# A change to a kernel

A Trainium2 kernel in raw Bass. Each change is traced through the code before it is run; then its result is given, and at the end why.

## The inputs

From the reference program:

~~~python
D_MODEL = 1024
BATCH = 1
SEQ = 256
DEPTH = 2
GRID_W = 64
CTX_LEN = 256
EPS = 1e-6
N_BRANCH = 4
MIX_W = D_MODEL // 4
ML_HEADS = 4
ML_W = MIX_W
ML_DH = ML_W // ML_HEADS
ML_CHUNK = 64
ML_CONV = 3
ML_STATE_COLS = 3 * ML_W + 4 * ML_HEADS
ML_COLS = ML_STATE_COLS + ML_W
GM_GROUPS = 4
GM_CHUNK = 128
GM_W = MIX_W
GM_DG = GM_W // GM_GROUPS
CV_W = MIX_W
CV_K = 31
FT_GROUPS = 4
FT_W = MIX_W
FT_DG = FT_W // FT_GROUPS
GM_OFF = ML_COLS
CV_OFF = GM_OFF + 2 * GM_W
FT_OFF = CV_OFF + 2 * CV_W
GATE_OFF = FT_OFF + FT_W
IN_COLS = GATE_OFF + N_BRANCH * D_MODEL
PEER_HEADS = 8
PEER_TOPK = 16
N_KEYS = 128
N_EXPERTS = N_KEYS * N_KEYS
PEER_DQ = 256
PEER_DK_HALF = PEER_DQ // 2
PEER_BLOCK = 128
N_MIXERS = 2
HEAD_DIM = 128
GDN_HEADS = D_MODEL // HEAD_DIM
GDN_CONV = 4
GDN_CHUNK = 64
NSA_Q_HEADS = D_MODEL // HEAD_DIM
NSA_KV_HEADS = NSA_Q_HEADS // 4
CMP_LEN = 32
CMP_STRIDE = 16
SLC_BLOCK = 64
SLC_TOPK = 16
WINDOW = 512
NSA_Q_BLOCK = 64
MEM_TOKENS = 256
MEM_HEADS = 4
def setup_inputs(seed=0):
    out = dict(first_inputs(seed))
    for name, value in second_inputs(seed + 1).items():
        if name != "x":
            out[name + "_2"] = value
    return out
def setup_inputs(seed=0):
    import zlib
    import numpy as np
    out = dict(_drawn_inputs(seed))
    spreads = {}
    factors = {'norm1_g': 4.612,
     'norm2_g': 4.021,
     'ml_conv_b': 46.9,
     'ml_norm_g': 8.0,
     'gm_ln_g': 8.0,
     'gm_ln_b': 8.0,
     'gm_b_s': 8.0,
     'cv_dw_b': 6.868,
     'cv_ln_g': 8.0,
     'cv_ln_b': 8.0,
     'rel_bias_2': 3.03,
     'norm_mix_w_2': 3.091,
     'norm_ffn_w_2': 2.884,
     'final_norm_w_2': 8.287,
     'mem_norm_w_2': 8.0,
     'gdn_norm_w_2': 5.701,
     'nsa_cmp_pos_k_2': 21.455,
     'nsa_cmp_pos_v_2': 23.211,
     'ffn_conv_b_2': 4.271}
    for name, (base, spread) in spreads.items():
        noise = np.random.default_rng([zlib.crc32(name.encode()), seed]).standard_normal(out[name].shape)
        drawn = base * np.exp(spread * noise) if base else spread * noise
        out[name] = jnp.asarray(drawn.astype(out[name].dtype))
    for name, factor in factors.items():
        out[name] = (out[name] * factor).astype(out[name].dtype)
    return out
~~~

## The kernel

This version passes the check below. Parts that the changes do not touch are left out, as marked.

~~~python
import numpy as np
from contextlib import ExitStack, contextmanager
import concourse.bass as bass
from concourse import mybir
F32 = mybir.dt.float32
U32 = mybir.dt.uint32
F32R = mybir.dt.float32r
ALU = mybir.AluOpType
ACT = mybir.ActivationFunctionType
AX = mybir.AxisListType
ds = bass.ds
P = 128
D = 1024
KD = D // P
# ... lines 15 to 20 left out
MIX = D // 4
# ... lines 22 to 43 left out
def stage(K, *names):
# ... lines 45 to 51 left out
        def _(pool):
            pool.sem_clear(range(retired[0].num, retired[-1].num + 1))
# ... lines 54 to 57 left out
class Chain:
    def __init__(self, engine, sem):
        self.engine, self.sem, self.count = engine, sem, 0
    def __call__(self, instruction):
        self.count += 1
        instruction.then_inc(self.sem, 1)
        self.engine.wait_ge(self.sem, self.count)
def load(K, *pairs, fill=()):
    with stage(K, "loaded") as (block, loaded):
        @block.sync
        def _(sp):
            for dst, src in pairs:
                sp.dma_start(dst, src).then_inc(loaded, 16)
            sp.wait_ge(loaded, 16 * len(pairs))
        @block.vector
        def _(dve):
            for dst, value in fill:
                dve.memset(dst, value)
def is_pair(acts):
    return type(acts) is tuple
# ... lines 78 to 91 left out
def project(K, weights, k_tiles, acts, jobs, width=256, ring=3, engine="scalar", lo_on="gpsimd", extra=(), buffers=None, ahead=0):
# ... lines 93 to 106 left out
    names = ["psum_ready", "psum_free", "step", "hi_ready", "lo_ready", "follow_step", "followed", "extra_in"] + [f"weights{r}" for r in range(ring)]
    K.uid += 1
    with ExitStack() as mem:
        held = buffers or Ring(K, mem, k_tiles, width, ring, split)
        wt, halves = held.wt, held.halves
        first = 1 if ahead and split else 0
        block, ready, free, step, hi_ready, lo_ready, follow_step, followed, extra_in, *loaded = mem.enter_context(stage(K, *names))
        def loads_of(n):
            return n // ring + (0 if n % ring < ahead else 1)
        @block.sync
        def _(sp):
            for n, (c0, cw, _b, _w, _e, _o) in enumerate(parts):
                if n < ahead:
# ... lines 120 to 133 left out
        def _(pe):
            for i, (n, o, w, t) in enumerate(items):
# ... lines 136 to 139 left out
                else:
                    if n >= ahead:
# ... lines 142 to 146 left out
                for k in range(k_tiles):
                    if t is None:
# ... lines 149 to 155 left out
        def split_hi(act, n):
            cw = parts[n][1]
            if n >= ahead:
# ... lines 159 to 162 left out
        def split_lo(dve, n):
            cw = parts[n][1]
            dve.wait_ge(hi_ready, n + 1 - first)
            dve.tensor_tensor(halves[1][:, n % 2, :, 0:cw], wt[:, n % ring, :, 0:cw],
                              halves[0][:, n % 2, :, 0:cw].bitcast(F32), ALU.subtract).then_inc(lo_ready, 1)
# ... lines 168 to 170 left out
        def follow_parts(dve):
            chain = Chain(dve, follow_step)
            if lo_on == "vector" and not first:
                split_lo(dve, 0)
            for n in range(len(parts)):
                if lo_on == "vector" and n + 1 < len(parts):
                    split_lo(dve, n + 1)
# ... lines 178 to 182 left out
        def split_lo_parts(pool):
            for n in range(first, len(parts)):
                split_lo(pool, n)
# ... lines 186 to 190 left out
        def program(split_part, evacuates):
            def run(eng):
                chain = Chain(eng, step) if evacuates else None
                if split and not first:
                    split_part(eng, 0)
                for n in range(len(parts)):
# ... lines 197 to 200 left out
                    for i in of_part[n]:
                        _n, o, w, t = items[i]
                        eng.wait_ge(ready, i + 1)
                        if i and engine == "vector":
                            eng.wait_ge(free, i)
                        if t is None:
# ... lines 207 to 216 left out
        block.scalar(program(split_hi, engine == "scalar"))
# ... lines 218 to 221 left out
        else:
            block.vector(program(split_lo, engine == "vector"))
def transpose(K, groups):
    nc = K.nc
    with stage(K, "turned", "free_even", "free_odd") as (block, turned, free_even, free_odd):
# ... lines 227 to 232 left out
        def _(pe):
            for i, (ins, out) in enumerate(groups):
                if i >= NB:
                    pe.wait_ge(frees[i % 2], i // 2 - 1)
                for j, a in enumerate(ins):
                    p = a.shape[0]
                    last = pe.transpose(bank(i)[:, j, :], a, K.ident[0:p, 0:p])
                last.then_inc(turned, 1)
        @block.scalar
        def _(act):
            for i in range(0, len(groups), 2):
                act.wait_ge(turned, i + 1)
                act.activation(groups[i][1], bank(i), ACT.Copy).then_inc(free_even, 1)
        @block.vector
        def _(dve):
            for i in range(1, len(groups), 2):
                dve.wait_ge(turned, i + 1)
                dve.tensor_copy(groups[i][1], bank(i)).then_inc(free_odd, 1)
def transpose_to_pair(K, groups, ahead=None):
    with stage(K, "turned", "hi_done", "lo_done", "first_in", "rest_in", "ahead_hi") as (block, turned, hi_done, lo_done, first_in, rest_in, ahead_hi):
# ... lines 253 to 256 left out
        def _(sp):
            if ahead:
                ahead.fetch(sp, first_in, rest_in)
                ahead.land(sp, first_in, rest_in)
        @block.tensor
        def _(pe):
            for i, (ins, out) in enumerate(groups):
                if i >= NB:
                    pe.wait_ge(lo_done, i - NB + 1)
                for j, a in enumerate(ins):
                    last = pe.transpose(bank(i)[:, j, :], a, K.ident[:, :])
                last.then_inc(turned, 1)
        @block.scalar
        def _(act):
            for i in range(len(groups)):
                act.wait_ge(turned, i + 1)
                act.activation(groups[i][1][0], bank(i), ACT.Copy).then_inc(hi_done, 1)
            if ahead:
                ahead.split_hi(act, first_in, ahead_hi)
        @block.vector
        def _(dve):
            for i in range(len(groups)):
                hi, lo = groups[i][1]
                dve.wait_ge(hi_done, i + 1)
                dve.tensor_tensor(lo, bank(i), hi.bitcast(F32), ALU.subtract).then_inc(lo_done, 1)
            if ahead:
                ahead.split_lo(dve, ahead_hi)
def rows_to_channels(K, rows, out, tiles, channels, ahead=None):
# ... lines 285 to 288 left out
            groups.append(([rows[:, t, (c + j) * P:(c + j + 1) * P] for j in range(n)],
                           both(out, slice(0, P), slice(c, c + n), slice(t * P, (t + 1) * P))))
    if is_pair(out):
        transpose_to_pair(K, groups, ahead)
    else:
        transpose(K, groups)
def inverse_root(K, values, add):
    with stage(K, "shifted", "rooted") as (block, shifted, rooted):
        @block.vector
        def _(dve):
            dve.tensor_scalar_add(values, values, add).then_inc(shifted, 1)
            dve.wait_ge(rooted, 1)
            dve.reciprocal(values, values)
        @block.scalar
        def _(act):
            act.wait_ge(shifted, 1)
            act.activation(values, values, ACT.Sqrt).then_inc(rooted, 1)
class Ahead:
    def __init__(self, tiles, hi=None, lo=None, raw=None):
        self.tiles, self.hi, self.lo, self.raw = tiles, hi, lo, raw
    def fetch(self, sp, first, rest):
        for i, tile in enumerate(self.tiles):
            for dst, src in tile:
                sp.dma_start(dst, src).then_inc(rest if i else first, 16)
    def land(self, sp, first, rest):
        sp.wait_ge(first, 16 * len(self.tiles[0]))
        if len(self.tiles) > 1:
            sp.wait_ge(rest, 16 * sum(len(tile) for tile in self.tiles[1:]))
# ... lines 317 to 325 stand in the diff
        self.ring = ring
        self.wt = mem.enter_context(K.nc.sbuf_tensor(f"wring{K.uid}", [P, ring, k_tiles, width], F32))
        self.halves = [mem.enter_context(K.nc.sbuf_tensor(f"w{h}{K.uid}", [P, 2, k_tiles, width], F32R)) for h in ("hi", "lo")] if split else None
    def ahead(self, weights, columns):
        tiles = [[(self.wt[:, n, :, 0:cw], weights[:, c0:c0 + cw].rearrange("(k p) n -> p k n", p=P))] for n, (c0, cw) in enumerate(columns)]
        if self.halves is None:
            return Ahead(tiles)
        cw = columns[0][1]
        return Ahead(tiles, self.halves[0][:, 0, :, 0:cw], self.halves[1][:, 0, :, 0:cw], self.wt[:, 0, :, 0:cw])
def norm(K, rows, tiles, gain_of, shift_of, out, chans=None, loads=(), prepare=None, ahead=None):
    n = len(tiles)
    ss = K.small[:, 0:n]
    groups = [(i, c) for i in range(n) for c in range(0, KD, 4)] if chans is not None else []
    with stage(K, "squared", "eps_added", "rooted", "step", "scaled", "turned", "hi_done", "lo_done", "loads_in", "first_in", "rest_in", "ahead_hi") as \
            (block, squared, eps_added, rooted, step, scaled, turned, hi_done, lo_done, loads_in, first_in, rest_in, ahead_hi):
        def bank(g):
            return K.ps[g % 8][:, :].rearrange("f (n p) -> f n p", n=4)
        @block.sync
        def _(sp):
            for dst, src in loads:
                sp.dma_start(dst, src).then_inc(loads_in, 16)
            if ahead:
                ahead.fetch(sp, first_in, rest_in)
            if loads:
                sp.wait_ge(loads_in, 16 * len(loads))
            if ahead:
                ahead.land(sp, first_in, rest_in)
        @block.scalar
        def _(act):
            for i, t in enumerate(tiles):
                if i:
                    act.wait_ge(squared, i)
                act.activation(K.junk[:, 0:D], rows[:, t, :], ACT.Square, scale=D ** -0.5, accum_out=ss[:, i:i + 1]).then_inc(squared, 1)
            act.wait_ge(eps_added, 1)
            act.activation(ss, ss, ACT.Sqrt).then_inc(rooted, 1)
            for g, (i, c) in enumerate(groups):
                if ahead and ahead.hi is not None and g == 2:
                    ahead.split_hi(act, first_in, ahead_hi)
                t = tiles[i]
                act.wait_ge(turned, g + 1)
                act.activation(chans[0][:, c:c + 4, t * P:(t + 1) * P], bank(g), ACT.Copy).then_inc(hi_done, 1)
        @block.vector
        def _(dve):
            chain = Chain(dve, step)
            if prepare:
                if loads:
                    dve.wait_ge(loads_in, 16 * len(loads))
                prepare(dve)
            dve.wait_ge(squared, n)
            dve.tensor_scalar_add(ss, ss, EPS).then_inc(eps_added, 1)
            dve.wait_ge(rooted, 1)
            chain(dve.reciprocal(ss, ss))
            if loads:
                dve.wait_ge(loads_in, 16 * len(loads))
            for i, t in enumerate(tiles):
                ins = dve.scalar_tensor_tensor(out=out[:, t, :], in0=rows[:, t, :], scalar=ss[:, i:i + 1], in1=gain_of(t), op0=ALU.mult, op1=ALU.mult)
                if shift_of:
                    chain(ins)
                    ins = dve.tensor_tensor(out[:, t, :], out[:, t, :], shift_of(t), ALU.add)
                ins.then_inc(scaled, 1)
            for g, (i, c) in enumerate(groups):
                t = tiles[i]
# ... lines 388 to 395 stand in the diff
                t = tiles[i]
                pe.wait_ge(scaled, i + 1)
                for j in range(4):
                    last = pe.transpose(bank(g)[:, j, :], out[:, t, (c + j) * P:(c + j + 1) * P], K.ident[:, :])
                last.then_inc(turned, 1)
def modulation(K, l, s_cols, mod, gain):
    gain_loads = [(gain[:, :], K.dram["norm1_g"][l:l + 1, :].broadcast_to([P, D]))]
    if l == 0:
        fresh_modulation(K, l, s_cols, mod, gain_loads)
        return []
    return [(mod[c][:, s, :], K.ada[l, s:s + 1, c * D:(c + 1) * D].broadcast_to([P, D])) for c in (1, 0) for s in range(2)] + gain_loads
def fresh_modulation(K, l, s_cols, mod, gain_loads):
    nc = K.nc
    w = K.dram["w_ada"][l]
    n_chunks = 6 * D // 512
    with nc.sbuf_tensor(f"ada_w{l}", [P, 2, KD, 512], F32) as wt, nc.sbuf_tensor(f"ada_b{l}", [2, 6 * D], F32) as ball, \
            nc.sbuf_tensor(f"ada_row{l}", [2, 2, 512], F32) as row:
        with stage(K, "w0", "w1", "bias_in", "gains_in", "row_ready", "row_sum", "row_stored", "mod_in") as \
                (block, w0, w1, bias_in, gains_in, row_ready, row_sum, row_stored, mod_in):
            loaded = (w0, w1)
            @block.sync
            def _(sp):
                for n in range(n_chunks):
                    if n >= 2:
                        sp.wait_ge(row_ready, n - 1)
                    sp.dma_start(wt[:, n % 2, :, :], w[:, n * 512:(n + 1) * 512].rearrange("(k p) n -> p k n", p=P))\
                      .then_inc(loaded[n % 2], 16)
                    if n == 0:
# ... lines 424 to 428 left out
            def _(pe):
                for n in range(n_chunks):
                    pe.wait_ge(loaded[n % 2], 16 * (n // 2 + 1))
                    if n >= 2:
                        pe.wait_ge(row_sum, n - 1)
                    for k in range(KD):
                        last = pe.matmul(K.ps[n % 2][0:2, :], s_cols[:, k, :], wt[:, n % 2, k, :], start=k == 0, stop=k == KD - 1)
                    last.then_inc(row_ready, 1)
            @block.vector
            def _(dve):
                dve.wait_ge(bias_in, 16)
                for n in range(n_chunks):
                    dve.wait_ge(row_ready, n + 1)
                    if n >= 2:
                        dve.wait_ge(row_stored, 16 * (n - 1))
                    dve.tensor_tensor(row[0:2, n % 2, :], K.ps[n % 2][0:2, :], ball[0:2, n * 512:(n + 1) * 512],
                                      ALU.add).then_inc(row_sum, 1)
# ... lines 446 to 460 left out
def mixers(K, l, hT, zTs, yT, shared, qk, vones, gates, osig, y, gm, ft, tiles, streams):
    nc = K.nc
    last_only = len(streams) == 1
    lo, n_t = tiles[0], len(tiles)
    t0 = lo * P
# ... lines 466 to 498 left out
    with ExitStack() as mem:
        def sb(name, shape, dt=F32, scope=mem):
            return scope.enter_context(nc.sbuf_tensor(f"mx_{name}{l}", shape, dt))
        raw = ExitStack()
        wt = sb("w", [P, ring, KD, 256], scope=raw)
        raw.close()
# ... lines 505 to 521 left out
        names = ["w_in0", "w_in1", "w_in2", "wb_in0", "wb_in1", "ml_in", "cv_in", "gm_in", "ft_in", "mask_in", "mod_in",
# ... lines 523 to 527 left out
                 "ft_timed", "ft_copied", "ft_done", "ft_out", "step"]
        with stage(K, *names) as \
                (block, w_in0, w_in1, w_in2, wb_in0, wb_in1, ml_in, cv_in, gm_in, ft_in, mask_in, mod_in,
# ... lines 531 to 535 left out
                 ft_timed, ft_copied, ft_done, ft_out, step):
# ... lines 537 to 585 left out
            def _(pool):
                for n in range(n_w):
                    pool.wait_ge(hi_ready, n + 1)
                    pool.tensor_tensor(w_lo[:, n % ring, :, :], wt[:, n % ring, :, :], w_hi[:, n % slots, :, :].bitcast(F32),
                                       ALU.subtract).then_inc(lo_ready, 1)
            @block.tensor
            def _(pe):
# ... lines 593 to 733 left out
                for i in range(halves_n):
# ... lines 735 to 757 left out
                    elif iteration(i) is not None:
# ... lines 759 to 765 left out
            def _(act):
# ... lines 767 to 772 left out
                def copy_conv():
                    act.wait_ge(cv_turned, 1)
                    for i in range(n_t // 2):
                        act.activation(cv_rows[:, lo + 2 * i:lo + 2 * i + 2, :], K.ps[4 + i][:, :].rearrange("p (t c) -> p t c", c=MIX), ACT.Copy).then_inc(cv_copied, 1)
# ... lines 777 to 817 left out
                for i in range(halves_n):
# ... lines 819 to 835 left out
                    elif iteration(i - 1) is not None:
                        weights_exp(iteration(i - 1))
                    elif i == sums_at + 2:
                        act.wait_ge(ml_stat, 1)
                        act.activation(ss[:, lo:4, :], ss[:, lo:4, :], ACT.Sqrt).then_inc(ml_root, 1)
# ... lines 841 to 848 left out
            def _(dve):
                chain = Chain(dve, step)
# ... lines 851 to 858 left out
                def normalise(which, src, gain_bias, normed):
                    chain(dve.reciprocal(mv[:, which, 0:n_t, 1], mv[:, which, 0:n_t, 1]))
                    for i, t in enumerate(tiles):
                        last = dve.tensor_scalar(src[:, t, :], src[:, t, :], mv[:, which, i, 0:1], mv[:, which, i, 1:2], ALU.subtract, ALU.mult)
# ... lines 863 to 868 left out
                def gate_rows():
# ... lines 870 to 880 left out
                    chain(dve.tensor_tensor(li_r[:, :, :], li_r[:, :, :], cum[:, :, :], ALU.subtract))
# ... lines 882 to 942 left out
                def collect(it):
                    h, d = divmod(it, 2)
                    dve.wait_ge(summed, it + 1)
                    o = K.ps[5][:, 0:260].rearrange("p (t c) -> p t c", c=65)[:, lo:4, :]
                    chain(dve.tensor_tensor(den[:, 0, lo:4], o[:, :, 64], gcol[:, d, lo:4, 1, h], ALU.max))
                    chain(dve.scalar_tensor_tensor(out=den[:, 1, lo:4], in0=o[:, :, 64], scalar=-1.0, in1=den[:, 0, lo:4], op0=ALU.mult, op1=ALU.max))
                    chain(dve.reciprocal(den[:, 1, lo:4], den[:, 1, lo:4]))
                    rd = den[:, 1, lo:4][:, :, None].broadcast_to([P, n_t, DH])
                    dst = hacc[:, lo:4, h * DH:(h + 1) * DH]
# ... lines 952 to 954 left out
                    else:
                        dve.tensor_tensor(tmp[:, lo:4, :], o[:, :, 0:64], rd, ALU.mult).then_inc(out_read, 1)
                        dve.wait_ge(out_read, it + 1)
                        chain(dve.tensor_tensor(dst, dst, tmp[:, lo:4, :], ALU.add))
                def memory_statistics():
                    chain(dve.tensor_tensor(sq[:, lo:4, :], hacc[:, lo:4, :], hacc[:, lo:4, :], ALU.mult))
                    chain(dve.tensor_reduce(ss[:, lo:4, :], sq[:, lo:4, :].rearrange("p t (h d) -> p t h d", h=4), AX.X, ALU.add))
                    dve.tensor_scalar(ss[:, lo:4, :], ss[:, lo:4, :], 1.0 / DH, EPS, ALU.mult, ALU.add).then_inc(ml_stat, 1)
                def memory_norm():
                    dve.wait_ge(ml_root, 1)
                    chain(dve.reciprocal(ss[:, lo:4, :], ss[:, lo:4, :]))
# ... lines 966 to 969 left out
                    chain(dve.tensor_tensor(hacc[:, lo:4, :], hacc[:, lo:4, :], ng[:, None, :].broadcast_to([P, n_t, MIX]), ALU.mult))
                    dve.tensor_tensor(hacc[:, lo:4, :], hacc[:, lo:4, :], osig[:, lo:4, :], ALU.mult).then_inc(ml_normed, 1)
# ... lines 972 to 977 left out
                dve.tensor_tensor(lf[:, :, :], lf[:, :, :], soft[:, :, :], ALU.subtract).then_inc(lf_done, 1)
# ... lines 979 to 991 left out
                for i in range(8, halves_n):
                    it = iteration(i)
                    if it is not None:
# ... lines 995 to 1011 left out
def add_scaled(K, x, scale_of):
    def evacuate(eng, chain, psum, c, t):
        w = psum.shape[1]
        if scale_of is None:
# ... lines 1016 to 1033 left out
class PeerRing:
    def __init__(self, K, mem, l, ring):
        self.ring, self.slots = ring, 3
        with K.nc.sbuf_tensor(f"pr_w{l}", [P, ring, KD, 256], F32) as raw:
            self.raw = raw
        self.lo = mem.enter_context(K.nc.sbuf_tensor(f"pr_wlo{l}", [P, ring, KD, 256], F32R))
        self.hi = mem.enter_context(K.nc.sbuf_tensor(f"pr_whi{l}", [P, self.slots, KD, 256], F32R))
    def ahead(self, tiles):
        return Ahead([[(self.raw[:, n, :, :], tiles[n])] for n in range(self.ring)], self.hi[:, 0, :, :], self.lo[:, 0, :, :], self.raw[:, 0, :, :])
def peer(K, l, hT, x, t0, held):
# ... lines 1044 to 1053 left out
    wt, w_lo, w_hi = held.raw, held.lo, held.hi
# ... lines 1055 to 1073 left out
    with ExitStack() as mem:
        def sb(name, shape, dt=F32, scope=mem):
            return scope.enter_context(nc.sbuf_tensor(f"pr_{name}{l}", shape, dt))
# ... lines 1077 to 1116 left out
        names = ["w_in0", "w_in1", "w_in2", "w_in3", "keys_in", "hi_ready", "lo_ready", "scored", "freed", "key_scored", "sc_copied", "topped",
                 "step", "shifted", "exped", "picked", "turned", "chosen", "hots_made", "paired", "copied",
                 "g_stored0", "g_stored1", "s_stored0", "s_stored1", "s_stored2", "ada_in0", "ada_in1", "row_ready", "row_copied",
                 "row_stored0", "row_stored1", "mod_in", "sg_in0", "sg_in1", "sg_in2", "v_lo", "mulled", "a_hi", "a_lo", "used", "outed", "scaled"]
        with stage(K, *names) as \
                (block, w_in0, w_in1, w_in2, w_in3, keys_in, hi_ready, lo_ready, scored, freed, key_scored, sc_copied, topped,
                 step, shifted, exped, picked, turned, chosen, hots_made, paired, copied,
                 g_stored0, g_stored1, s_stored0, s_stored1, s_stored2, ada_in0, ada_in1, row_ready, row_copied,
                 row_stored0, row_stored1, mod_in, sg_in0, sg_in1, sg_in2, v_lo, mulled, a_hi, a_lo, used, outed, scaled):
# ... lines 1126 to 1128 left out
            def _(sp):
# ... lines 1130 to 1165 left out
                for n in range(ring, first_v + lag - PH):
# ... lines 1167 to 1181 left out
                    if c is not None:
                        fetch_ada(c)
                    c = ada_after(m)
                    if c is not None:
# ... lines 1186 to 1200 left out
            def _(pool):
                def split_lo(n):
                    s = n % slots
                    pool.wait_ge(hi_ready, n)
                    pool.tensor_tensor(w_lo[:, n % ring, :, :], wt[:, n % ring, :, :], w_hi[:, s, :, :].bitcast(F32),
                                       ALU.subtract).then_inc(lo_ready, 1)
                for n in range(first_v):
                    if n + 1 < first_v:
                        split_lo(n + 1)
            @block.tensor
            def _(pe):
# ... lines 1212 to 1231 left out
                def turn(p):
# ... lines 1233 to 1240 left out
                    last.then_inc(turned, 1)
# ... lines 1242 to 1259 left out
                for n in range(first_v):
# ... lines 1261 to 1270 left out
                    if ada_after(m) is not None:
# ... lines 1272 to 1298 left out
            def _(act):
# ... lines 1300 to 1331 left out
                def take_choice(p):
                    act.wait_ge(turned, p + 1)
# ... lines 1334 to 1355 left out
                for n in range(first_v):
# ... lines 1357 to 1372 left out
                    if ada_after(m) is not None:
# ... lines 1374 to 1378 left out
            def _(dve):
                chain = Chain(dve, step)
# ... lines 1381 to 1386 left out
                def choose(p):
# ... lines 1388 to 1401 left out
                    chain(dve.tensor_scalar(row_no[:, 0, :], place[:, 0, :], float(B8), float(B8), ALU.max, ALU.subtract))
# ... lines 1403 to 1407 left out
                    chain(dve.tensor_tensor(half[:, 1, :], place[:, 0, :], place[:, 1, :], ALU.subtract))
# ... lines 1409 to 1420 left out
                    dve.tensor_tensor(g, bests, bests[:, :, 0:1].broadcast_to([P, 2 * PH, TOPK]), ALU.subtract).then_inc(shifted, 1)
# ... lines 1422 to 1444 left out
                def split_v(m):
                    n = first_v + m
                    dve.wait_ge(hi_ready, n)
                    dve.tensor_tensor(w_lo[:, n % ring, :, :], wt[:, n % ring, :, :], w_hi[:, n % slots, :, :].bitcast(F32),
                                      ALU.subtract).then_inc(v_lo, 1)
                for m in range(U):
# ... lines 1451 to 1453 left out
                    dve.tensor_tensor(a2[1][:, m % aslots, :, :], a[:, m % aslots, :, :], a2[0][:, m % aslots, :, :].bitcast(F32),
                                      ALU.subtract).then_inc(a_lo, 1)
                dve.wait_ge(mod_in, 32)
                for o in range(outs):
# ... lines 1458 to 1460 left out
                    dve.tensor_tensor(tmp[:, o % 2, :], K.ps[(6 + o) % 8][:, :], mod5[:, tok // 2, c * 512:(c + 1) * 512], ALU.mult).then_inc(scaled, 1)
                    dve.wait_ge(scaled, o + 1)
                    dst = x[:, tok, c * 512:(c + 1) * 512]
                    dve.tensor_tensor(dst, dst, tmp[:, o % 2, :], ALU.add)
def branch_inputs(K, l, hT, tiles, streams, qk, vones, gates, osig, y, gm, ft, ring):
# ... lines 1466 to 1469 left out
    with ExitStack() as mem:
        def sb(name, shape):
            return mem.enter_context(nc.sbuf_tensor(f"bi_{name}{l}", shape, F32))
# ... lines 1473 to 1515 left out
        project(K, K.dram["w_in"][l], KD, hT, [
# ... lines 1517 to 1521 left out
            (O_OFF, MIX, False, tiles, copy_to(lambda o, t: osig[:, t, :], ACT.Sigmoid))], width=MIX + 16, ring=2, buffers=ring, ahead=2)
def first_layer(K, l, x, s_cols):
# ... lines 1524 to 1529 left out
    with ExitStack() as mem:
        def sb(name, shape, scope=mem):
            return scope.enter_context(nc.sbuf_tensor(f"{name}_l{l}", shape, F32))
        hT = tuple(mem.enter_context(nc.sbuf_tensor(f"hT{h}_l{l}", [P, KD, TALL], F32R)) for h in ("hi", "lo"))
# ... lines 1534 to 1537 left out
        with nc.sbuf_tensor(f"mod01_l{l}", [P, 2, 2, D], F32) as mod01, nc.sbuf_tensor(f"h_l{l}", [P, 4, D], F32) as h, \
                nc.sbuf_tensor(f"gain1_l{l}", [P, D], F32) as gain1:
# ... lines 1540 to 1544 left out
            norm(K, x, all_tiles, lambda t: mod[1][:, t // 2, :], lambda t: mod[0][:, t // 2, :], h, hT, loads=loads, prepare=add_one_times_gain,
                 ahead=ring.ahead(K.dram["w_in"][l], [(0, MIX), (MIX, MIX)]))
# ... lines 1547 to 1550 left out
        with ExitStack() as rows:
# ... lines 1552 to 1566 left out
            project(K, K.dram["w_out"][l], KD, yT, [(0, D, False, tiles, add_scaled(K, x, lambda t: mod2[:, t // 2, :]))],
                    width=512, ring=2, engine="vector", extra=extra)
# ... lines 1569 to 1572 left out
        with ExitStack() as second:
            sb("norm_hole", [P, (120 - 24 - 8 * held.ring) * 256], second)
            h = sb("h2", [P, 4, D], second)
            norm(K, x, tiles, lambda t: mod34[:, 1, t // 2, :], lambda t: mod34[:, 0, t // 2, :], h, hT, prepare=scale_of_second, ahead=held.ahead(K.dram["peer_w_q"][l]))
# ... lines 1577 to 1580 left out
        def _(pe):
            for i, (lhsT, rhs) in enumerate(jobs):
                last = pe.matmul(K.ps[i // 4][:, (i % 4) * P:(i % 4 + 1) * P], lhsT, rhs, start=True, stop=True)
                if i % 4 == 3:
                    last.then_inc(done, 1)
        @block.vector
        def _(dve):
            chain = Chain(dve, step)
            for half in range(len(jobs) // 4):
                dve.wait_ge(done, half + 1)
                evacuate(dve, chain, half, K.ps[half][:, :].rearrange("p (h c) -> p h c", h=4))
def gated_delta(K, j, qkv, ba, z, cat):
    nc = K.nc
    with ExitStack() as mem:
        def sb(name, shape, scope=mem):
            return scope.enter_context(nc.sbuf_tensor(f"gd_{name}", shape, F32))
# ... lines 1597 to 1608 left out
            def _(dve):
                chain = Chain(dve, step)
                dve.tensor_tensor(g[:, :, :], ba[:, :, GH:2 * GH], par[:, 1, :][:, None, :].broadcast_to([P, 2, GH]), ALU.add).then_inc(biased, 1)
                dve.wait_ge(act_step, 5)
                chain(dve.tensor_single_scalar(g[:, :, :], g[:, :, :], 0.0, ALU.max))
                chain(dve.tensor_tensor(g[:, :, :], g[:, :, :], soft[:, :, :], ALU.add))
                chain(dve.tensor_tensor(g[:, :, :], g[:, :, :], par[:, 2, :][:, None, :].broadcast_to([P, 2, GH]), ALU.mult))
                dve.tensor_single_scalar(g[:, :, :], g[:, :, :], -1.0, ALU.mult)
            @block.scalar
            def _(act):
                chain = Chain(act, act_step)
                chain(act.activation(beta[:, :, :], ba[:, :, 0:GH], ACT.Sigmoid))
                chain(act.activation(par[:, 2, :], par[:, 0, :], ACT.Exp))
                act.wait_ge(biased, 1)
                chain(act.activation(soft[:, :, :], g[:, :, :], ACT.Abs))
                chain(act.activation(soft[:, :, :], soft[:, :, :], ACT.Exp, scale=-1.0))
                chain(act.activation(soft[:, :, :], soft[:, :, :], ACT.Ln, bias=1.0))
        n_u = 2 * GH
        with nc.sbuf_tensor("gd_sq", [P, n_u, T1], F32) as sq, nc.sbuf_tensor("gd_unit", [P, n_u, n_u], F32) as unit, \
                nc.sbuf_tensor("gd_inv_norm", [n_u, T1], F32) as inv_norm:
            load(K, (unit[:, :, :], K.dram["c_unit16"]))
            with stage(K, "squared", "summed") as (block, squared, summed):
                @block.scalar
                def _(act):
                    for i in range(0, n_u, 4):
                        act.activation(sq[:, i:i + 4, :], qkv[:, i:i + 4, :], ACT.Square).then_inc(squared, 1)
                @block.tensor
                def _(pe):
                    for i in range(n_u):
                        pe.wait_ge(squared, i // 4 + 1)
                        last = pe.matmul(K.ps[0][0:n_u, 0:T1], unit[:, i, :], sq[:, i, :], start=i == 0, stop=i == n_u - 1)
                    last.then_inc(summed, 1)
                @block.vector
                def _(dve):
                    dve.wait_ge(summed, 1)
                    dve.tensor_copy(inv_norm[:, :], K.ps[0][0:n_u, 0:T1])
# ... lines 1645 to 1647 left out
                def _(pe):
                    for i in range(n_u):
                        ins = pe.matmul(K.ps[i // 2][:, (i % 2) * T1:(i % 2 + 1) * T1], K.ident[0:n_u, i:i + 1].broadcast_to([n_u, P]),
                                        inv_norm[:, :], start=True, stop=True)
                        if i % 2:
                            ins.then_inc(spread, 1)
                @block.vector
                def _(dve):
                    for i in range(n_u // 2):
                        dve.wait_ge(spread, i + 1)
                        dve.tensor_tensor(qkv[:, 2 * i:2 * i + 2, :], qkv[:, 2 * i:2 * i + 2, :],
                                          K.ps[i][:, :].rearrange("p (u t) -> p u t", u=2), ALU.mult)
# ... lines 1660 to 1662 left out
        with stage(K, "summed", "copied") as (block, summed, copied):
            @block.tensor
            def _(pe):
                for t in range(2):
                    pe.matmul(K.ps[0][:, t * GH:(t + 1) * GH], K.tri[:, :], g[:, t, :], start=True, stop=True)
                    last = pe.matmul(K.ps[0][:, (2 + t) * GH:(3 + t) * GH], K.ones[:, :], g[:, t, :], start=True, stop=True)
                last.then_inc(summed, 1)
            @block.vector
            def _(dve):
                dve.wait_ge(summed, 1)
                dve.tensor_copy(gcs[:, :, :, :], K.ps[0][:, 0:4 * GH].rearrange("p (a t h) -> p a t h", a=2, t=2)).then_inc(copied, 1)
                dve.wait_ge(copied, 1)
                dve.tensor_tensor(kd[:, :, :], gcs[:, 1, :, :], gcs[:, 0, :, :], ALU.subtract).then_inc(copied, 1)
            @block.scalar
            def _(act):
                act.wait_ge(copied, 2)
                act.activation(eg[:, :, :], gcs[:, 0, :, :], ACT.Exp)
                act.activation(kd[:, :, :], kd[:, :, :], ACT.Exp)
# ... lines 1681 to 1722 left out
            def _(act):
                for n in range(4):
                    act.wait_ge(ranged, n + 1)
                    act.activation(low[:, n, :, :], low[:, n, :, :], ACT.Exp, scale=-1.0)
                    act.activation(att[:, n, :, :], att[:, n, :, :], ACT.Exp).then_inc(exped, 1)
        inv_t = sb("inv_t", [P, 4, 4, P])
        with ExitStack() as solve:
# ... lines 1730 to 1735 left out
                def _(dve):
                    for n in range(4):
                        dve.tensor_copy(inv[:, n, :, :], K.ident[:, None, :].broadcast_to([P, 4, P]))
                @block.scalar
                def _(act):
                    for n in range(4):
                        act.activation(inv_t[:, n, :, :], K.ident[:, None, :].broadcast_to([P, 4, P]), ACT.Copy)
            with stage(K, "parted", "mid_psum", "mid_copied", "joined", "subbed") as (block, parted, mid_psum, mid_copied, joined, subbed):
                @block.gpsimd
                def _(pool):
                    for m in range(28):
                        lv, n = divmod(m, 4)
                        if m >= 4:
                            pool.wait_ge(mid_psum, m - 3)
                        pool.tensor_tensor(part[:, n, :, :], low[:, n, :, :], level[:, lv, :][:, None, :].broadcast_to([P, 4, P]),
                                           ALU.mult).then_inc(parted, 1)
# ... lines 1752 to 1773 left out
                def _(act):
                    for m in range(28):
                        n = m % 4
                        act.wait_ge(mid_psum, m + 1)
                        if m >= 4:
                            act.wait_ge(joined, m - 3)
                        act.activation(mid[:, n, :, :], K.ps[n][:, :].rearrange("p (h c) -> p h c", h=4), ACT.Copy).then_inc(mid_copied, 1)
                @block.vector
                def _(dve):
                    for m in range(28):
# ... lines 1784 to 1789 left out
                        dve.tensor_tensor(inv[:, n, :, :], inv[:, n, :, :], K.ps[b + 1][:, :].rearrange("p (h c) -> p h c", h=4),
                                          ALU.subtract).then_inc(subbed, 1)
# ... lines 1792 to 1798 left out
            def _(dve):
                for half in range(2):
                    hs = slice(4 * half, 4 * half + 4)
                    dve.tensor_tensor(vb[:, 0, hs, :], vtok[:, 0, hs, :], over(beta[:, 0, :], half), ALU.mult)
                    dve.tensor_tensor(ktok[:, 0, hs, :], ktok[:, 0, hs, :], over(kd[:, 0, :], half), ALU.mult)
# ... lines 1804 to 1829 left out
            def _(dve):
                chain = Chain(dve, step)
                for t in range(2):
                    chain(dve.tensor_tensor(vb[:, t, :, :], o[:, t, :, :], o[:, t, :, :], ALU.mult))
                    chain(dve.tensor_reduce(ss[:, t, :], vb[:, t, :, :], AX.X, ALU.add))
                dve.tensor_single_scalar(ss[:, :, :], ss[:, :, :], 1.0 / P, ALU.mult)
# ... lines 1836 to 1838 left out
            def _(dve):
                chain = Chain(dve, step)
                for t in range(2):
                    ov = o[:, t, :, :]
                    chain(dve.tensor_tensor(ov, ov, ss[:, t, :][:, :, None].broadcast_to([P, GH, P]), ALU.mult))
                    chain(dve.tensor_tensor(ov, ov, gain[:, None, :].broadcast_to([P, GH, P]), ALU.mult))
                    dve.tensor_tensor(cat[:, t, 0:D].rearrange("p (h c) -> p h c", h=GH), ov,
                                      z[:, t, :].rearrange("p (h c) -> p h c", h=GH), ALU.mult)
def attend(K, items, scale):
# ... lines 1848 to 1850 left out
    with ExitStack() as mem:
        def sb(name, shape):
            return mem.enter_context(nc.sbuf_tensor(f"at_{name}{K.uid}", shape, F32))
# ... lines 1854 to 1856 left out
        with stage(K, "scored", "scaled", "maxed", "exped", "turned", "pt_ready", "outed", "finished", "step") as \
                (block, scored, scaled, maxed, exped, turned, pt_ready, outed, finished, step):
            @block.tensor
            def _(pe):
                def score(n):
                    q, k = items[n][0:2]
                    if n >= 2:
                        pe.wait_ge(scaled, n - 1)
                    pe.matmul(K.ps[n % 2][:, 0:k.shape[1]], q, k, start=True, stop=True).then_inc(scored, 1)
                score(0)
                for n in range(N):
# ... lines 1868 to 1875 left out
                    last.then_inc(turned, 1)
# ... lines 1877 to 1883 left out
            def _(act):
                for n in range(N):
                    width = items[n][1].shape[1]
                    act.wait_ge(maxed, n + 1)
                    if n >= 2:
                        act.wait_ge(turned, n - 1)
                    act.activation(pr[:, n % 2, 0:width], sc[:, n % 2, 0:width], ACT.Exp, bias=neg_max[:, n:n + 1],
                                   accum_out=total[:, n:n + 1]).then_inc(exped, 1)
                    act.wait_ge(turned, n + 1)
# ... lines 1893 to 1896 left out
            def _(dve):
                chain = Chain(dve, step)
                def head(n):
# ... lines 1900 to 1905 left out
                    if bias is None:
                        dve.tensor_single_scalar(s, K.ps[n % 2][:, 0:width], scale, ALU.mult).then_inc(scaled, 1)
                    else:
                        dve.scalar_tensor_tensor(out=s, in0=K.ps[n % 2][:, 0:width], scalar=scale, in1=bias,
                                                 op0=ALU.mult, op1=ALU.add).then_inc(scaled, 1)
                    dve.wait_ge(scaled, n + 1)
# ... lines 1912 to 1926 left out
def memory_attention(K, l, mem_rows, qmT, cat, ring):
    nc = K.nc
    with ExitStack() as mem:
        def sb(name, shape):
            return mem.enter_context(nc.sbuf_tensor(f"ma_{name}{l}", shape, F32))
        mT = tuple(mem.enter_context(nc.sbuf_tensor(f"ma_mT{h}{l}", [P, KD, T1], F32R)) for h in ("hi", "lo"))
        with nc.sbuf_tensor(f"ma_gain{l}", [P, D], F32) as gain, nc.sbuf_tensor(f"ma_h{l}", [P, 2, D], F32) as h:
            norm(K, mem_rows, [0, 1], lambda t: gain[:, :], None, h, mT, loads=[(gain[:, :], K.dram["mem_norm_w"][l:l + 1, :].broadcast_to([P, D]))],
                 ahead=ring.ahead(K.dram["mem_w_kv"][l], [(c, 256) for c in range(0, 768, 256)]))
# ... lines 1936 to 1941 left out
def gdn_layer(K, l, j, hT, cat, qmT, ring):
    nc = K.nc
    with ExitStack() as mem:
        def sb(name, shape, scope=mem):
            return scope.enter_context(nc.sbuf_tensor(f"gl_{name}", shape, F32))
# ... lines 1947 to 1973 left out
def sparse_attention(K, j, hT, cat, qmT, ring):
    nc = K.nc
    with ExitStack() as mem:
        def sb(name, shape, scope=mem):
            return scope.enter_context(nc.sbuf_tensor(f"ns_{name}", shape, F32))
# ... lines 1979 to 2004 left out
                def _(pe):
                    for h in range(GH):
                        pe.matmul(K.ps[h][:, 0:W], rel[:, h:h + 1].broadcast_to([32, P]), hot[:, :], start=True, stop=True).then_inc(spread, 1)
                @block.scalar
                def _(act):
                    for h in range(GH):
                        act.wait_ge(spread, h + 1)
                        act.activation(wide[:, h, :], K.ps[h][:, 0:W], ACT.Copy).then_inc(copied, 1)
                @block.sync
                def _(sp):
                    sp.wait_ge(copied, GH)
                    sp.dma_start(K.skew.rearrange("h p w -> p h w"), wide[:, :, :]).then_inc(stored, 16)
                    sp.wait_ge(stored, 16)
                    sp.dma_start(bias[:, :, :], bass.AP(K.skew.tensor, P - 1, [[W - 1, P], [P * W, GH], [1, T1]])).then_inc(skewed, 16)
                    sp.wait_ge(skewed, 16)
                @block.vector
                def _(dve):
                    dve.wait_ge(skewed, 16)
                    dve.tensor_tensor(bias[:, :, P:T1], bias[:, :, P:T1], causal[:, None, :].broadcast_to([P, GH, P]), ALU.add)
        kcT, vc = sb("kcT", [P, 2, N_CMP]), sb("vc", [N_CMP, 2, P])
        for which, (pos_in, w1_in, w2_in) in enumerate(((K.dram["pos_k"], K.dram["w1_k"], K.dram["w2_k"]), (K.dram["pos_v"], K.dram["w1_v"], K.dram["w2_v"]))):
# ... lines 2026 to 2060 left out
                    def _(act):
                        act.wait_ge(hidden, 1)
                        act.activation(hid[:, :, :], K.ps[0][:, 0:2 * N_CMP].rearrange("p (g n) -> p g n", g=2), ACT.Silu).then_inc(acted, 1)
        with ExitStack() as tmp:
# ... lines 2065 to 2071 left out
            with stage(K, "scored", "shifted", "exped", "step", "weighted", "turned", "copied", "outed") as \
                    (block, scored, shifted, exped, step, weighted, turned, copied, outed):
                @block.tensor
                def _(pe):
# ... lines 2076 to 2084 left out
                    for b in range(4):
# ... lines 2086 to 2088 left out
                        last.then_inc(turned, 1)
# ... lines 2090 to 2096 left out
                def _(act):
                    act.wait_ge(shifted, 1)
                    act.activation(s[:, :, :, 0:N_CMP], s[:, :, :, 0:N_CMP], ACT.Exp).then_inc(exped, 1)
                    for b in range(4):
                        act.wait_ge(turned, b + 1)
# ... lines 2102 to 2144 left out
def conv_glu(K, l, hT, x, normed):
    nc = K.nc
    J = D_FF // P
    with ExitStack() as mem:
        def sb(name, shape, scope=mem):
            return scope.enter_context(nc.sbuf_tensor(f"gu_{name}{l}", shape, F32))
        actT = tuple(mem.enter_context(nc.sbuf_tensor(f"gu_act{h}{l}", [P, J, T1], F32R)) for h in ("hi", "lo"))
        cw, cb = sb("cw", [P, J, 3]), sb("cb", [P, J])
        dn_w = sb("dn_w", [P, 4, D])
        with ExitStack() as up:
            w = sb("w", [P, 3, KD, T1], up)
            halves = tuple(up.enter_context(nc.sbuf_tensor(f"gu_w{h}{l}", [P, 2, KD, T1], F32R)) for h in ("hi", "lo"))
# ... lines 2157 to 2164 left out
            with stage(K, "w0", "w1", "w2", "gate_psum", "value_psum", "padded", "step", "conved", "acted", "closed",
# ... lines 2166 to 2219 left out
                def _(dve):
                    chain = Chain(dve, step)
                    def split_lo(n):
                        dve.wait_ge(hi_ready, n)
                        dve.tensor_tensor(halves[1][:, n % 2, :, :], w[:, n % 3, :, :], halves[0][:, n % 2, :, :].bitcast(F32),
                                          ALU.subtract).then_inc(lo_ready, 1)
# ... lines 2226 to 2258 left out
        halves = tuple(mem.enter_context(nc.sbuf_tensor(f"dn_{h}{l}", [P, 3, D], F32R)) for h in ("hi", "lo"))
# ... lines 2260 to 2262 left out
            def _(sp):
                for k in range(4, J):
                    sp.wait_ge(lo_ready, k - 3)
                    sp.dma_start(w[:, k % 4, :], K.dram["ffn_w_down"][l][k * P:(k + 1) * P, :]).then_inc(loaded[k % 4], 16)
            @block.scalar
            def _(act):
                for k in range(J):
                    if k >= 4:
                        act.wait_ge(loaded[k % 4], 16 * (k // 4))
                    if k >= 3:
                        act.wait_ge(used, k - 2)
                    act.activation(halves[0][:, k % 3, :], w[:, k % 4, :], ACT.Copy).then_inc(hi_ready, 1)
# ... lines 2275 to 2294 left out
def second_block(K, x):
    nc = K.nc
    with nc.sbuf_tensor("mem_rows", [P, 2, D], F32) as mem_rows:
        load(K, (mem_rows[:, :, :], K.dram["mem"].rearrange("(t p) d -> p t d", p=P)))
        for l in range(DEPTH):
            def normed(tag, weights, hT, ahead, loads=()):
                with nc.sbuf_tensor(f"b2_gain{tag}", [P, D], F32) as gain, nc.sbuf_tensor(f"b2_h{tag}", [P, 2, D], F32) as h:
                    norm(K, x, [0, 1], lambda t: gain[:, :], None, h, hT, loads=[(gain[:, :], weights.broadcast_to([P, D])), *loads], ahead=ahead)
            with ExitStack() as mix:
                def sb(name, shape):
                    return mix.enter_context(nc.sbuf_tensor(f"b2_{name}{l}", shape, F32))
                cat, qmT = sb("cat", [P, 2, CAT]), sb("qmT", [P, MEM_H, T1])
                with nc.sbuf_tensor(f"b2_hThi{l}", [P, KD, T1], F32R) as hi, nc.sbuf_tensor(f"b2_hTlo{l}", [P, KD, T1], F32R) as lo:
                    hT = (hi, lo)
                    with ExitStack() as upper:
                        upper.enter_context(nc.sbuf_tensor(f"b2_hole{l}", [P, 60 * 256], F32))
# ... lines 2311 to 2315 left out
                catT = tuple(mix.enter_context(nc.sbuf_tensor(f"b2_catT{h}{l}", [P, CAT // P, T1], F32R)) for h in ("hi", "lo"))
# ... lines 2317 to 2320 left out
            with nc.sbuf_tensor(f"b2_fThi{l}", [P, KD, T1], F32R) as hi, nc.sbuf_tensor(f"b2_fTlo{l}", [P, KD, T1], F32R) as lo:
                conv_glu(K, l, (hi, lo), x, normed)
def build(nc, K):
    K.nc = nc
    K.uid = K.stages = 0
    K.sems = [[nc.alloc_semaphore(name=f"set{s}_{i}") for i in range(SEMS)] for s in range(2)]
    with ExitStack() as mem:
        def sb(name, shape):
            return mem.enter_context(nc.sbuf_tensor(name, shape, F32))
        K.ps = [mem.enter_context(nc.psum_tensor(f"bank{i}", [P, 512], F32)) for i in range(8)]
        K.ident, K.ones, K.tri, K.iota = sb("ident", [P, P]), sb("ones", [P, P]), sb("tri", [P, P]), sb("iota", [P, P])
        K.junk, K.small = sb("junk", [P, D]), sb("small", [P, 256])
# ... lines 2333 to 2335 left out
        with nc.sbuf_tensor("grid_pos", [P, 2, D], F32) as pos:
# ... lines 2337 to 2340 left out
                def _(dve):
                    dve.tensor_tensor(x[:, 2:4, :], x[:, 2:4, :], pos[:, :, :], ALU.add)
                @block.scalar
                def _(act):
                    act.activation(s_cols[:, :, :], s_cols[:, :, :], ACT.Silu)
# ... lines 2346 to 2348 left out
        with nc.sbuf_tensor("mid_gain", [P, D], F32) as gain:
            norm(K, x2, [0, 1], lambda t: gain[:, :], None, x2, loads=[(gain[:, :], K.dram["final_norm_g"].broadcast_to([P, D]))])
        second_block(K, x2)
        with nc.sbuf_tensor("fin_gain", [P, D], F32) as gain, nc.sbuf_tensor("fin_rows", [P, 2, D], F32) as rows:
# ... lines 2353 to 2355 left out
                def _(sp):
                    sp.dma_start(K.out.rearrange("(t p) d -> p t d", p=P), rows[:, :, :]).then_inc(stored, 16)
                    sp.wait_ge(stored, 16)
# ... lines 2359 to 2443 left out
~~~

## The check

Each version is built for the chip and then run in the instruction-level simulator with its race detector on. The run must end, and the outputs must be finite and agree with the reference within bounds. A version can fail by a data race, a semaphore race, a deadlock, NaN or inf, wrong values, a read of memory that it has not written, or a refusal by the build. The simulator fills memory that was never written with NaN and refuses most reads of bytes that still belong to an earlier tile.

## Change 1, to the kernel above

~~~diff
--- before.py
+++ after.py
@@ -317,9 +317,9 @@
     def split_hi(self, act, first, hi_done):
         act.wait_ge(first, 16 * len(self.tiles[0]))
         act.activation(self.hi, self.raw, ACT.Copy).then_inc(hi_done, 1)
-    def split_lo(self, dve, hi_done):
-        dve.wait_ge(hi_done, 1)
-        dve.tensor_tensor(self.lo, self.raw, self.hi.bitcast(F32), ALU.subtract)
+    def split_lo(self, engine, hi_done):
+        engine.wait_ge(hi_done, 1)
+        engine.tensor_tensor(self.lo, self.raw, self.hi.bitcast(F32), ALU.subtract)
 class Ring:
     def __init__(self, K, mem, k_tiles, width, ring, split=True):
         K.uid += 1
@@ -388,8 +388,10 @@
                 cols = slice(t * P, (t + 1) * P)
                 dve.wait_ge(hi_done, g + 1)
                 dve.tensor_tensor(chans[1][:, c:c + 4, cols], bank(g), chans[0][:, c:c + 4, cols].bitcast(F32), ALU.subtract).then_inc(lo_done, 1)
-                if ahead and ahead.lo is not None and g == 2:
-                    ahead.split_lo(dve, ahead_hi)
+        @block.gpsimd
+        def _(pool):
+            if ahead and ahead.lo is not None:
+                ahead.split_lo(pool, ahead_hi)
         @block.tensor
         def _(pe):
             for g, (i, c) in enumerate(groups):
~~~

### Trace

1. The diff, hunk by hunk.
 - `Ahead.split_lo`: the parameter `dve` becomes `engine`. The wait on `hi_done`, the operands and the ALU op are the same.
 - `norm`, vector body: `if ahead and ahead.lo is not None and g == 2: ahead.split_lo(dve, ahead_hi)` is removed.
 - `norm`, new `@block.gpsimd` body: one wait `ahead_hi >= 1`, then one subtract that reads `raw` and `hi` and writes `lo`, all in SBUF. No PSUM bank, shape or name of a semaphore changes.

2. Rename. `transpose_to_pair` still calls `ahead.split_lo(dve, ahead_hi)` positionally, so the new parameter name breaks no call. This closes at once.

3. Can the new Pool wait be met? The increment is `act.activation(self.hi, self.raw, ACT.Copy).then_inc(hi_done, 1)`, called in `norm` at `g == 2`. It needs at least three groups. With `chans` given, groups number `2 * n`: for two tiles g = 0..3, for four tiles g = 0..7. The printed calls with `ahead` pass `hT` or `mT`, so g == 2 exists. `Ring.ahead` returns either both halves or neither, and `PeerRing.ahead` gives both, so the `hi` and `lo` conditions agree. `ahead_hi` goes 0 to 1 once, and Pool waits for 1.
 Could a cycle form? Scalar waits for `first_in` at 16 × `len(self.tiles[0])`, from sync, which waits for nothing from Pool. Nothing waits on Pool's subtract inside the block. No cycle.

4. Does the vector engine lose an order it used? At g = 2 it formerly waited for `ahead_hi`. Its remaining waits are `hi_done >= g + 1`: 1, 2, 3, ... and those guard its reads of `bank(g)` and `chans[0]`. Its `lo_done` increments are unchanged, one per group. The removed wait guarded only `hi` and `raw`, which moved with it.

5. Are the bytes Pool reads complete? `raw` is written by the DMA or DMAs of the first tile. Scalar waits for the full 16 of each of them, and the Trainium skill's DMA page says that the full increment means all data landed. Scalar's copy then increments on completion, and Pool waits for that. So DMA, scalar, Pool form a chain for both `raw` and `hi`. The rest tiles go to `wt[:, 1]` and up under `rest_in`, other slots than slot 0.

6. Does Pool now write `lo` too early? The old write came after vector had scaled every tile; the new one may run while vector still scales tile 1, 2 or 3, reading `gain_of(t)` and writing `out`. For `Ring`, `wt` and the two halves are separate tensors entered in `mem`. For `PeerRing`, `raw` is released before `lo` of the same shape is allocated, so `lo` may well stand on the bytes of `raw`. Then Pool's write falls where the DMA wrote during the same block, bytes that `h2` and the other live buffers cannot share.
 The subtract is then in place, element for element. `peer` does the same form on Pool: `w_lo[:, n % ring]` from `wt[:, n % ring]`. Scalar has finished reading `raw` before Pool overwrites it, by `ahead_hi`. Each Q7 core touches only its own 16 partitions, so the in-place form crosses no core. The placement lines for the ring of `second_block` (2311 to 2315) and `first_layer` (1534 to 1537) are left out; the printed `b2_hole` of 60 × 256 × 4 = 61440 bytes exceeds gain plus h, 4096 + 8192 bytes.

7. Legal on Pool? Both inputs and the output are SBUF, partition 0, at most `[128, 8, 512]`-like three-dimensional patterns. GPSIMD may not touch PSUM, and `bank(g)` stays on vector. F32R output with a bitcast F32 input is the form of `split_lo` in `project`. Contention with a vector op of two SBUF inputs costs time under the skill's shared-port lock, not data.

8. Neighbours on Pool. `stage` already gives Pool `sem_clear` of the retired set. The current names come from one of two sets in `K.sems`, so is the clear aimed at `ahead_hi` of this stage? `retired` names the other set by the two-set scheme; the selecting lines are left out. Other stages, such as the one with `parted`, also add a Pool body beside this clear. With no `ahead` the body is empty, as is sync's in `transpose_to_pair` without one.

9. Who orders the unsignalled Pool write with the next stage? The matmuls of the following `project` or `peer` read `lo` of part 0 with `first = 1`, no `lo_ready` for it. The order is the block's end, which carried the vector form too, also without an increment. The exit code is not printed; `load` likewise leaves `dve.memset` to it. A weaker exit for Pool would be a race, but no printed line indicates one.

10. Weighing. No cycle, no unwritten read and no illegal operand appears; arithmetic is the same subtract. The riskiest access is Pool's write of `lo`, closed before by `engine.wait_ge(hi_done, 1)` and afterwards by the block boundary. The forecast is a pass, with the residual risk a data race at that boundary.

Verdict before the run: it passes the check (chance of passing: 90 in 100).

### Result

The version failed with a data race.

~~~text
RaceCondition: Single-core race (core 0)
WRITE(wring1) without proper synchronization with prior op READ(wring1) which is Pool instruction #6, but this WRITE is only synchronized with Pool instructions through #4. The current op is SDMA packets on HWDGE queue of SP (qSPDynamicHW) engines 0,1,2,3,4,5,6,7,8,9,10,11,12,13,14,15 (#28 on engine 0).
Prior Instruction I-465 :  PL TensorTensor wait:S[set0_11]>=1 out=[dt.float32r@wlo1_set:[[4352, 128], [272, 8], [1, 256]]] in=[dt.float32@wring1_set:[[4352, 128], [272, 8], [1, 256]], dt.float32@whi1_set:[[4352, 128], [272, 8], [1, 256]]] op=AluOpType.subtract 
Current Instruction I-567 :  SP DMACopy out=[dt.float32@wring1_set:[[4352, 128], [272, 8], [1, 256]]] in=[dt.float32@w_in_in_set+1552:[[6416, 128], [821248, 8], [1, 256]]] queue=qSPDynamicHW mode=Copy oob_is_err=True cce_op=AluOpType.bypass single_packet=False ant_dge_precooked=True  update:S[set0_8]+=16
~~~

## Trying a fix

The message pairs Pool's subtract in `norm`, I-465, instruction #6, reading `wring1` after `S[set0_11]>=1`, with a later SP DMA, I-567, that overwrites slot 0 of `wring1`. `ahead_hi` is the twelfth name of `norm`, so index 11. The DMA increments `set0_8`, which is `weights0` in `project`. Column 1552 is `CV_OFF`, 1040 + 512. The DMA is ordered after Pool only through #4: the block's end does not wait for #6. With `first = 1` no later `lo_ready` counts that subtract, so the slot's reuse likely waits for nothing that covers it. The change set this off with `ahead.split_lo(pool, ahead_hi)`, which signals nothing. A repair must make Pool wait for its subtract's completion before leaving. `Ahead.split_lo` does this for both callers, and protects the `lo` write and later clears too. No other printed Pool body leaves an unsignalled operation.

~~~diff
--- before.py
+++ after.py
@@ -320,5 +320,6 @@
     def split_lo(self, engine, hi_done):
         engine.wait_ge(hi_done, 1)
-        engine.tensor_tensor(self.lo, self.raw, self.hi.bitcast(F32), ALU.subtract)
+        engine.tensor_tensor(self.lo, self.raw, self.hi.bitcast(F32), ALU.subtract).then_inc(hi_done, 1)
+        engine.wait_ge(hi_done, 2)
 class Ring:
     def __init__(self, K, mem, k_tiles, width, ring, split=True):
~~~

Scalar raises `ahead_hi` to 1, and the subtract raises it to 2 on completion. Pool then waits for 2, so its reads of `raw` and `hi` and its write of `lo` are finished before it leaves the block. The second increment is ordered after the wait for 1, and no other waiter uses the name; the count adds no semaphore. The remaining risk is a block exit that does not carry Pool's wait to SP, or another race behind this one. Chance of passing: 90 in 100.

The patched version passed the check.

The run confirms that waiting for the subtract's completion closes the race; it was not run on a chip. The patch cures the fault and keeps the subtract on Pool. Pool gives up leaving the block with it in flight; vector in `transpose_to_pair` now waits too, a wait no run tested alone. "A repair must make Pool wait" is too strong: another engine of the block could wait for that increment. "No other printed Pool body" overlooks `pool.sem_clear`, which is unsignalled too. How the slot's reuse waits was a guess at left-out lines, marked likely.

## Why change 1 failed

The rule: an overwrite needs order after the completion of every earlier read, and the simulator's race detector showed that the block's end gave none for Pool. Formerly the subtract ran on vector, where the block's end likely covered it.

A chip may be exposed too; the exit code is not printed. By the Trainium skill's PSUM page an increment on a trailing nop does not signal completion, while one on a drain does; if the exit relies on the former for Pool, a refill could corrupt `lo`.

The trace in hindsight. Step 9 asked the right question and closed it wrongly: "The order is the block's end, which carried the vector form too". That a block's end waits for Pool's completion was assumed. It also looked only at matmuls reading `lo`, not at the later DMA that overwrites `raw`. `for n in range(first, len(parts))` showed that with `first` = 1 `project` never signals part 0's low half.

Step 4 missed what the move lost: the order at the block's end, which the subtract had on vector and did not have on Pool. Step 10 repeats the error as the closing line for the riskiest access, though it did rank the boundary race as the residual risk. The printed race is on the subtract's read of `raw`, where step 10 named its write of `lo`. The patched version supplies the missing completion wait.

To carry over. When an unsignalled instruction moves to another engine, find a completion increment on the new engine and a wait on it, or an explicit drain of that engine with a signal behind it, to order every later reader of its output and every later overwrite of its inputs or its output, including DMA refills in later stages. Do not count a block's end as that order without evidence.
